# A change to a kernel

A Trainium2 kernel in Tile for eight cores. Each change is traced through the code before it is run; then its result is given, and at the end why.

## The inputs

From the reference program:

~~~python
D_MODEL = 1024
BATCH = 1
SEQ = 512
DEPTH = 1
D_PLE = 256
M_HEADS = 4
M_QK = 128
M_V = 256
M_WIDTH = M_HEADS * M_V
M_CHUNK = 64
CONV_W = 4
A_HEADS = 8
A_DH = 64
A_WIDTH = A_HEADS * A_DH
IDX_HEADS = 8
IDX_DH = 64
TOPK_MAX = 256
Q_BLOCK = 128
REL_BUCKETS = 32
REL_MAX_DIST = 128
D_MIX = M_WIDTH + A_WIDTH
EPS = 1e-6
PROJ_SIZES = [
    M_HEADS * M_QK,
    M_HEADS * M_QK,
    M_WIDTH,
    M_WIDTH,
    M_WIDTH,
    2 * M_HEADS,
    A_WIDTH,
    A_WIDTH,
    A_WIDTH,
    A_WIDTH,
    IDX_HEADS * IDX_DH,
    IDX_DH,
    IDX_HEADS,
]
PROJ_TOTAL = int(sum(PROJ_SIZES))
SPLIT_POINTS = [int(v) for v in np.cumsum(PROJ_SIZES)[:-1]]
kernel_name = "hybrid_mlstm_dsa_parallel_heads"
_drawn_inputs = setup_float32
def setup_float32(seed: int = 0) -> dict:
    key = jax.random.key(0)
    ks = jax.random.split(key, 16)
    f32 = jnp.float32
    x = jax.random.normal(ks[0], (BATCH, SEQ, D_MODEL), f32)
    p = jax.random.normal(ks[1], (DEPTH, BATCH, SEQ, D_PLE), f32)
    w_in = jax.random.normal(ks[2], (DEPTH, D_MODEL, PROJ_TOTAL), f32) * D_MODEL ** -0.5
    i_bias = 0.1 * jax.random.normal(ks[3], (DEPTH, M_HEADS), f32)
    f_bias = jnp.linspace(3.0, 6.0, M_HEADS, dtype=f32)[None] + 0.1 * jax.random.normal(ks[4], (DEPTH, M_HEADS), f32)
    b_gate = jnp.concatenate([i_bias, f_bias], axis=-1)
    conv_w = jax.random.normal(ks[5], (DEPTH, CONV_W, 2 * M_HEADS * M_QK), f32) * CONV_W ** -0.5
    w_out = jax.random.normal(ks[6], (DEPTH, D_MIX, D_MODEL), f32) * D_MIX ** -0.5
    norm_in = 1.0 + 0.1 * jax.random.normal(ks[7], (DEPTH, D_MODEL), f32)
    m_norm = 1.0 + 0.1 * jax.random.normal(ks[8], (DEPTH, M_WIDTH), f32)
    rel_bias = 0.5 * jax.random.normal(ks[9], (REL_BUCKETS, A_HEADS), f32)
    w_ple = jax.random.normal(ks[10], (DEPTH, D_PLE, D_MODEL), f32) * D_PLE ** -0.5
    w_ple_gate = jax.random.normal(ks[11], (DEPTH, D_MODEL, D_MODEL), f32) * D_MODEL ** -0.5
    norm_final = 1.0 + 0.1 * jax.random.normal(ks[12], (D_MODEL,), f32)
    return {"x": x, "p": p, "w_in": w_in, "b_gate": b_gate, "conv_w": conv_w, "w_out": w_out,
            "norm_in": norm_in, "m_norm": m_norm, "rel_bias": rel_bias, "w_ple": w_ple,
            "w_ple_gate": w_ple_gate, "norm_final": norm_final}
def setup_float32(seed=0):
    import zlib
    import numpy as np
    out = dict(_drawn_inputs(seed))
    spreads = {}
    factors = {}
    for name, (base, spread) in spreads.items():
        noise = np.random.default_rng([zlib.crc32(name.encode()), seed]).standard_normal(out[name].shape)
        drawn = base * np.exp(spread * noise) if base else spread * noise
        out[name] = __import__('jax').numpy.asarray(drawn.astype(out[name].dtype))
    for name, factor in factors.items():
        out[name] = (out[name] * factor).astype(out[name].dtype)
    return out
def setup_inputs():
    return {k: jnp.asarray(v).astype(jnp.bfloat16) for k, v in setup_float32(0).items()}
~~~

## The kernel

This version passes the check below.

~~~python
import math
import numpy as np
from concourse import mybir
import concourse.bass as bass
from concourse.libnrt import PhysicalAddress, logical_to_physical_core_id
from concourse.replica_groups import get_cc_xor_peer_info
f32 = mybir.dt.float32
bf = mybir.dt.bfloat16
ALU = mybir.AluOpType
AF = mybir.ActivationFunctionType
AX = mybir.AxisListType
ET = mybir.EngineType
CORES = ("core_a", "core_b", "hbm")
EPS = 1e-6
BIG = 1e30
GRP = [list(range(8))]
def input_shard_spec():
    return {"p": (None, None, CORES, None), "x": (None, CORES, None), "m_norm": (None, CORES)}
def _bf16(a):
    import ml_dtypes
    return np.ascontiguousarray(a.astype(ml_dtypes.bfloat16))
def _constants():
    p = np.arange(128)
    rowsel = np.zeros((12, 4, 128))
    for i in range(4):
        for part in range(3):
            rowsel[part * 4 + i, i, :] = 1.0
    dist = np.maximum(511 - np.arange(1024), 0)
    lg = np.log(np.maximum(dist, 1).astype(np.float32) / np.float32(16))
    large = 16 + (lg / np.float32(math.log(8.0)) * np.float32(16)).astype(np.int32)
    bucket = np.where(dist < 16, dist, np.minimum(large, 31))
    onehot = (np.arange(32)[:, None] == bucket[None, 320:576]).astype(np.float64)
    onehot[31, :] -= 1.0
    half = p // 64
    t = p % 64
    mask = np.zeros((8, 128, 256))
    for c in range(8):
        s = half[:, None] * 256 + np.arange(256)[None, :]
        mask[c] = np.where(s <= (c * 64 + t)[:, None], 0.0, -BIG)
    return _bf16(onehot), _bf16(mask), _bf16(rowsel.reshape(12, 512))
def kernel(tc, ins, outs):
    nc = tc.nc
    V, S, G, T = nc.vector, nc.scalar, nc.gpsimd, nc.tensor
    oh_np, mask_np, rs_np = _constants()
    oh_d = nc.inline_tensor(oh_np, name="k_oh")
    mask_d = nc.inline_tensor(mask_np, name="k_mask")
    rs_d = nc.inline_tensor(rs_np, name="k_rs")
    win = ins["w_in"][0]
    x_d = ins["x"][0]
    with tc.sbuf_pool(name="sb", bufs=1) as sb, \
            tc.sbuf_pool(name="wk", bufs=2) as wk, \
            tc.psum_pool(name="ps", bufs=4) as ps, \
            tc.tile_pool(name="dr", bufs=1, space=bass.MemoryType.DRAM) as drp:
        def mm_tile(shape, dt=f32, name="mm"):
            return ps.tile(shape, dt, name=name, tag="mm", bufs=3)
        def ms_tile(shape, dt=f32, name="ms"):
            return ps.tile(shape, dt, name=name, tag="ms", bufs=1)
        def lg_tile(shape, dt=f32, name="lg"):
            return ps.tile(shape, dt, name=name, tag="lg", bufs=4)
        def st(shape, name, dt=bf):
            return sb.tile(shape, dt, name=name)
        def dma(out, in_):
            return nc.sync.dma_start(out=out, in_=in_)
        def wload(tile_ap, off, n, k0=0, k1=8):
            return dma(tile_ap, win[128 * k0:128 * k1, bass.ds(off, n)].rearrange("(k p) n -> p k n", p=128))
        ikr = st([128, 8, 64], "ikr")
        uT = st([128, 8, 512], "uT")
        uTv = uT[:].rearrange("p k (r t) -> p k r t", r=8)
        qr = st([128, 8, 64], "qr")
        kr = st([128, 9, 512], "kr")
        vr = st([128, 8, 4, 64], "vr")
        azr = st([128, 8, 64], "azr")
        hr = st([128, 8, 2, 64], "hr")
        mxr = st([1, 8, 64], "mxr")
        g8r = st([128, 9, 8], "g8r", f32)
        qkx = st([128, 2, 512], "qkx")
        evs = [st([128, 8, 256], "ev%d" % f) for f in range(2)]
        wrm = st([128, 512], "wrm")
        V.memset(wrm[:], 0.0)
        ones_b = st([128, 128], "ones_b")
        G.memset(ones_b[:], 1.0)
        ident_t = st([128, 128], "ident")
        G.affine_select(out=ident_t[:], in_=ones_b[:], pattern=[[-1, 128]], compare_op=ALU.is_equal, fill=0.0, base=0, channel_multiplier=1)
        ident = ident_t[:]
        def after(inst, dep):
            tc.add_manual_dep(inst.ins, dep.ins.name, mybir.DependencyInfo(mybir.DependencyClass.Sync, mybir.DependencyReason.DATA), reason="queue order")
        with tc.manual_schedule(engines={ET.PE, ET.Activation, ET.DVE, ET.Pool, ET.SP}), \
                tc.collective(replica_groups=GRP, shared_outs=[ikr[:], uT[:], qr[:], kr[:], vr[:], azr[:], hr[:], mxr[:], qkx[:], g8r[:]] + [e[:] for e in evs], sems=13) as cc:
            s_ik, s_u, s_q, s_k, s_v, s_z, s_h, s_m, s_x, s_l, s_g, *s_os = cc.sems
            local = nc.gpsimd.remote_dma_broadcast_local_sem_inc
            def bc(*a, **k):
                return cc.remote_dma_broadcast_einops(*a, local_sem=s_l, **k)
            def token():
                return G.memset(tokt[:], 0.0)
            pair_t = st([128, 2, 64], "pair_b")
            G.affine_select(out=pair_t[:], in_=ones_b[:].rearrange("p (a b) -> p a b", a=2), pattern=[[0, 2], [-1, 64]], compare_op=ALU.is_equal, fill=0.0, base=0, channel_multiplier=1)
            G.affine_select(out=pair_t[:], in_=pair_t[:], pattern=[[0, 2], [-1, 64]], compare_op=ALU.not_equal, fill=1.0, base=-64, channel_multiplier=1)
            pair = st([128, 128], "pair", f32)
            G.tensor_copy(pair[:], pair_t[:].rearrange("p a b -> p (a b)"))
            ceps1 = st([128, 1], "ceps1", f32)
            G.memset(ceps1[:], EPS)
            iqbd = st([128, 4, 2, 64], "iqbd")
            G.memset(iqbd[:], 0.0)
            V.memset(qr[:], 0.0)
            x2 = st([128, 512], "x2")
            dma(x2[:], x_d.rearrange("t (d f) -> d t f", d=2))
            gn8 = st([8, 128], "gn8")
            nc.sync.dma_start(out=gn8[:], in_=ins["norm_in"][0].rearrange("(k p) -> k p", p=128))
            wik = st([128, 8, 72], "wik")
            S.dma_start(out=wik[:], in_=win[:, 6664:6736].rearrange("(k p) n -> p k n", p=128))
            wiq = st([128, 8, 512], "wiq")
            for q in range(4):
                dma(wiq[:, 2 * q:2 * q + 2, :], win[256 * q:256 * q + 256, 6152:6664].rearrange("(k p) n -> p k n", p=128))
            pid = nc.sync.partition_id()
            head = pid // 2
            wif = st([128, 8, 8], "wif")
            dma(wif[:], win[:, 4096:4104].rearrange("(k p) n -> p k n", p=128))
            maskc = st([128, 256], "maskc")
            dma(maskc[:], mask_d[bass.ds(pid, 1), :, :].rearrange("a p f -> (a p) f"))
            oh = st([32, 256], "oh")
            dma(oh[:], oh_d[:, :])
            rb = st([32, 8], "rb")
            dma(rb[:], ins["rel_bias"][:, :])
            bg = st([128, 8], "bg")
            dma(bg[:], ins["b_gate"][0:1, :].to_broadcast([128, 8]))
            w2 = st([128, 8, 128], "w2")
            wload(w2[:, 0:4, 0:64], pid * 64 + 4104, 64, 0, 4)
            wload(w2[:, 0:4, 64:128], pid * 64 + 4616, 64, 0, 4)
            S.preload_act_table_set("natural_log_exp_and_others")
            tokt = st([128, 1], "tokt", f32)
            delta = pair_t[:, 0, :]
            gpid = nc.gpsimd.partition_id()
            ghead = gpid // 2
            Lx = st([128, 129], "Lx", f32)
            G.memset(Lx[:, 0:1], 3e38)
            mrg = st([128, 130], "mrg", f32)
            G.memset(mrg[:, 129:130], -0.1 * BIG)
            def warm(n):
                wp = mm_tile([128, 512], name="wp")
                for _ in range(n):
                    T.matmul(wp[:], lhsT=wrm[:, 0:128], rhs=wrm[:], start=True, stop=True)
            warm(5)
            tp = mm_tile([128, 4, 2, 64], bf, name="tp")
            for c in range(4):
                T.transpose(tp[:, c, :, :].rearrange("p a b -> p (a b)"), x2[:, 128 * c:128 * c + 128], ident)
            ssq = st([128, 1], "ssq", f32)
            sqj = st([128, 512], "sqj")
            S.activation(out=sqj[:], in_=x2[:], func=AF.Square, accum_out=ssq[:])
            gcp = mm_tile([128, 8], bf, name="gcp")
            T.transpose(gcp[:], gn8[:], ident[0:8, 0:8])
            gcol = st([128, 8], "gcol", f32)
            V.tensor_copy(gcol[:], gcp[:])
            xg = st([128, 8, 64], "xg")
            V.tensor_tensor(out=xg[:].rearrange("p (d c) t -> p c d t", d=2), in0=tp[:], in1=gcol[:].rearrange("p (d c) -> p c d", d=2).unsqueeze(3).broadcast_to([128, 4, 2, 64]), op=ALU.mult)
            ssp = ms_tile([128, 64], name="ssp")
            T.matmul(ssp[:], lhsT=ssq[:].broadcast_to([128, 128]), rhs=pair[:, 0:64], start=True, stop=True)
            rstd = st([128, 64], "rstd", f32)
            S.activation(out=rstd[:], in_=ssp[:], func=AF.Ln, scale=1.0 / 1024, bias=ceps1[:])
            S.activation(out=rstd[:], in_=rstd[:], func=AF.Exp, scale=-0.5)
            warm(3)
            uTo = st([128, 8, 64], "uTo")
            for hf in range(2):
                V.tensor_tensor(out=uTo[:, 4 * hf:4 * hf + 4, :], in0=xg[:, 4 * hf:4 * hf + 4, :], in1=rstd[:].unsqueeze(1).broadcast_to([128, 4, 64]), op=ALU.mult)
            ikp = mm_tile([128, 64], name="ikp")
            for k in range(8):
                for d in range(2):
                    T.matmul(ikp[64 * d:64 * d + 64, :], lhsT=wik[:, k, 0:64], rhs=uTo[:, k, :], start=k == 0, stop=k == 7)
            iko = st([128, 64], "iko")
            S.activation(out=iko[:], in_=ikp[:], func=AF.Copy)
            n_ik = bc(ikr[:], iko[:], remote_sem=s_ik, repeat="R p f -> S p R f")
            n_u = bc(uTv, uTo[:], remote_sem=s_u, repeat="R p k f -> S p k R f")
            tok_u = token()
            cc.wait_inc(s_ik, n_ik, acquire=[ikr[:]])
            cc.wait_inc(s_u, n_u, acquire=[uT[:]])
            iwp = ms_tile([128, 4], name="iwp")
            for k in range(8):
                for d in range(2):
                    T.matmul(iwp[64 * d:64 * d + 64, :], lhsT=uTo[:, k, :], rhs=wik[:, k, 64 + d::2], start=k == 0, stop=k == 7)
            iqp = mm_tile([128, 4, 64], name="iqp")
            for k in range(8):
                for j in range(4):
                    T.matmul(iqp[:, j, :], lhsT=wiq[:, k, 128 * j:128 * j + 128], rhs=uTo[:, k, :], start=k == 0 and j == 0, stop=k == 7, skip_group_check=True)
            gp = mm_tile([64, 8], name="gp")
            for k in range(8):
                T.matmul(gp[:], lhsT=uTo[:, k, :], rhs=wif[:, k, :], start=k == 0, stop=k == 7)
            iws = st([128, 4], "iws", f32)
            V.tensor_scalar(out=iws[:], in0=iwp[:], scalar1=float(64 ** -0.5 * 8 ** -0.5), scalar2=None, op0=ALU.mult)
            wsel = st([128, 4, 64], "wsel")
            V.tensor_tensor(out=wsel[:], in0=delta.unsqueeze(1).broadcast_to([128, 4, 64]), in1=iws[:].unsqueeze(2).broadcast_to([128, 4, 64]), op=ALU.mult)
            V.memset(evs[0][:], 0.0)
            S.activation(out=iqbd[0:64, :, 0, :], in_=iqp[0:64], func=AF.Copy)
            S.activation(out=iqbd[64:128, :, 1, :], in_=iqp[64:128], func=AF.Copy)
            g8o = st([64, 8], "g8o", f32)
            S.activation(out=g8o[:], in_=gp[:], func=AF.Copy)
            for arm in tc.SwitchCoreId([ET.Pool], n=128):
                par = arm.logical & 1
                n_g = bc(g8r[64 * par:64 * par + 64, 1 - par:9 - par, :], g8o[:], remote_sem=s_g, repeat="R p f -> S p R f")
            cc.wait_inc(s_g, n_g, acquire=[g8r[:]])
            after(wload(w2[:, 4:8, 0:64], pid * 64 + 4104, 64, 4, 8), tok_u)
            wload(w2[:, 4:8, 64:128], pid * 64 + 4616, 64, 4, 8)
            wv = st([128, 8, 192], "wv")
            for k0 in (0, 4):
                wload(wv[:, k0:k0 + 4, 0:128], pid * 128 + 1024, 128, k0, k0 + 4)
                wload(wv[:, k0:k0 + 4, 128:192], pid * 64 + 5128, 64, k0, k0 + 4)
            po = st([64, 256], "po")
            dma(po[:], ins["p"][0, 0])
            small = st([5, 128], "small")
            dma(small[0:4, :], ins["conv_w"][0][:, bass.ds(head * 128 + (pid % 2) * 512, 128)])
            dma(small[4:5, :], ins["m_norm"][:, :])
            rsl = st([12, 4, 128], "rsl")
            dma(rsl[:].rearrange("p a b -> p (a b)"), rs_d[:, :])
            wz = st([128, 8, 128], "wz")
            wload(wz[:], pid * 128 + 3072, 128)
            wqk = st([128, 8, 128], "wqk")
            wload(wqk[:], head * 128 + (pid % 2) * 512, 128)
            w3 = st([128, 8, 64], "w3")
            wload(w3[:], pid * 64 + 5640, 64)
            wo_ = st([128, 8, 128], "wo_")
            wload(wo_[:], pid * 128 + 2048, 128)
            bdr = drp.tile([8, 256], bf, name="bdr")
            bias = st([128, 4, 640], "bias")
            b0 = bdr[:]
            wple = st([128, 2, 1024], "wple")
            wout = st([128, 12, 1024], "wout")
            wg = st([128, 8, 1024], "wg")
            gfin = st([128, 512], "gfin")
            sel_t = st([128, 2, 2, 64], "sel")
            G.affine_select(out=sel_t[:], in_=ones_b[:].unsqueeze(1).broadcast_to([128, 2, 128]).rearrange("p j (a b) -> p j a b", a=2), pattern=[[-64, 2], [0, 2], [-1, 64]], compare_op=ALU.is_equal, fill=0.0, base=0, channel_multiplier=1)
            sel = sel_t[:].rearrange("p j a b -> p j (a b)")
            ones_f = st([128, 128], "ones_f", f32)
            G.memset(ones_f[:], 1.0)
            tri_t = st([128, 128], "tri", f32)
            G.affine_select(out=tri_t[:], in_=ones_f[:], pattern=[[1, 128]], compare_op=ALU.is_ge, fill=0.0, base=0, channel_multiplier=-1)
            zer = st([128, 512], "zer", f32)
            G.memset(zer[:], 0.0)
            swap_t = st([128, 128], "swap", f32)
            G.affine_select(out=swap_t[:], in_=zer[:, 0:128], pattern=[[-1, 128]], compare_op=ALU.not_equal, fill=1.0, base=64, channel_multiplier=1)
            G.affine_select(out=swap_t[:], in_=swap_t[:], pattern=[[-1, 128]], compare_op=ALU.not_equal, fill=1.0, base=-64, channel_multiplier=1)
            flip_t = st([128, 128], "flip")
            G.affine_select(out=flip_t[:], in_=zer[:, 0:128], pattern=[[1, 128]], compare_op=ALU.not_equal, fill=1.0, base=-63, channel_multiplier=1)
            G.affine_select(out=flip_t[:], in_=flip_t[:], pattern=[[1, 128]], compare_op=ALU.not_equal, fill=1.0, base=-191, channel_multiplier=1)
            flip, tri, swap = flip_t[:], tri_t[:], swap_t[:]
            mhalf = st([128, 1], "mhalf", f32)
            G.memset(mhalf[:], -0.5)
            pad = st([128, 515], "pad")
            G.memset(pad[:, 0:3], 0.0)
            qkscale = st([128, 1], "qkscale", f32)
            G.memset(qkscale[0:64], 0.125)
            G.memset(qkscale[64:128], 1.0)
            c1e18 = st([128, 1], "c1e18", f32)
            G.memset(c1e18[:], 1e-18)
            ceps = st([128, 1], "ceps", f32)
            G.memset(ceps[:], float(math.log(EPS)))
            k256 = st([1, 128], "k256")
            G.memset(k256[:], 256.0)
            G.memset(bias[:], 0.0)
            G.memset(evs[1][:], 0.0)
            rel = st([128, 4, 512], "rel")
            for j in range(4):
                qk = lg_tile([128, 512], name="qk")
                T.matmul(qk[:], lhsT=iqbd[:, j, :, :], rhs=ikr[:], start=True, stop=True)
                if j % 2 == 0:
                    S.activation(out=rel[:, j, :], in_=qk[:], func=AF.Relu)
                else:
                    V.tensor_scalar(out=rel[:, j, :], in0=qk[:], scalar1=0.0, scalar2=None, op0=ALU.max)
            scp = mm_tile([128, 256], name="scp")
            for j in range(4):
                for hf in range(2):
                    T.matmul(scp[64 * hf:64 * hf + 64, :], lhsT=wsel[:, j, :], rhs=rel[:, j, 256 * hf:256 * hf + 256], start=j == 0, stop=j == 3)
            sc0 = st([128, 256], "sc0", f32)
            V.tensor_tensor(out=sc0[:], in0=scp[:], in1=maskc[:], op=ALU.add)
            scw = st([128, 256], "scw", f32)
            marks = []
            def topk(r0, r1):
                for r in range(r0, r1):
                    src = sc0 if r == 0 else scw
                    marks.append(V.max(out=Lx[:, 1 + 8 * r:9 + 8 * r], in_=src[:]))
                    if r < 15:
                        V.match_replace(out=scw[:], in_to_replace=Lx[:, 1 + 8 * r:9 + 8 * r], in_values=src[:], imm_value=-3e38)
            topk(0, 6)
            bsb = st([8, 256], "bsb")
            bp = mm_tile([8, 256], name="bp")
            T.matmul(bp[:], lhsT=rb[:], rhs=oh[:], start=True, stop=True)
            S.activation(out=bsb[:], in_=bp[:], func=AF.Copy)
            def proj(w, name, m=128):
                pt = mm_tile([m, 512], name=name)
                for k in range(8):
                    T.matmul(pt[:], lhsT=w[:, k, :], rhs=uT[:, k, :], start=k == 0, stop=k == 7)
                return pt
            def wpart(t, name, a, b):
                return dma(t[:, a:b, :], ins[name][0][128 * a:128 * b, :].rearrange("(k p) n -> p k n", p=128))
            p2 = proj(w2, "p2")
            qkT = st([128, 512], "qkT")
            gi = st([128, 4, 2], "gi", f32)
            G.tensor_tensor(out=gi[:].unsqueeze(3), in0=g8r[:, 1::2, :].rearrange("p i (a h) -> p i a h", a=2)[:, :, :, bass.ds(ghead, 1)],
                            in1=bg[:].rearrange("p (a h) -> p a h", a=2)[:, :, bass.ds(ghead, 1)].unsqueeze(1).broadcast_to([128, 4, 2, 1]), op=ALU.add)
            fabs = st([128, 4], "fabs", f32)
            S.activation(out=fabs[:], in_=gi[:, :, 1], func=AF.Abs)
            S.activation(out=fabs[:], in_=fabs[:], func=AF.Exp, scale=-1.0)
            lf = st([128, 4], "lf", f32)
            S.activation(out=lf[:], in_=gi[:, :, 1], func=AF.Relu, scale=-1.0)
            S.activation(out=fabs[:], in_=fabs[:], func=AF.Ln, bias=1.0)
            G.tensor_tensor(out=lf[:], in0=lf[:], in1=fabs[:], op=ALU.add)
            pl = st([128, 3], "pl", f32)
            G.tensor_copy(pl[:, 0:1], lf[:, 0:1])
            for q in (1, 2):
                G.tensor_tensor(out=pl[:, q:q + 1], in0=pl[:, q - 1:q], in1=lf[:, q:q + 1], op=ALU.add)
            pvs = [lg_tile([128, 192], name="pv") for _ in range(4)]
            def pvmm(k0, k1):
                for k in range(k0, k1):
                    for i in range(4):
                        T.matmul(pvs[i][:], lhsT=uT[:, k, 128 * i:128 * i + 128], rhs=wv[:, k, :], start=k == 0, stop=k == 7)
            bp_ = ms_tile([128, 4], name="bcum")
            pvmm(0, 1)
            T.matmul(bp_[:], lhsT=tri, rhs=lf[:], start=True, stop=False, skip_group_check=True)
            T.matmul(bp_[:, 1:4], lhsT=ones_f[:], rhs=pl[:], start=False, stop=True, skip_group_check=True)
            ab = st([128, 2, 4], "ab", f32)
            S.activation(out=ab[:, 1, :], in_=bp_[:], func=AF.Copy, scale=-1.0)
            S.activation(out=qkT[:], in_=p2[:], func=AF.Copy, scale=qkscale[:])
            qs = qkT[0:64, :].rearrange("p (s f) -> p s f", s=8)
            G.tensor_tensor(out=ab[:, 0, :], in0=gi[:, :, 0], in1=ab[:, 1, :], op=ALU.subtract)
            abv = ab[:, 0, :]
            parts = st([128, 3, 4], "parts")
            res = st([128, 2, 4], "res", f32)
            G.tensor_copy(parts[:, 0, :], abv)
            G.tensor_tensor(out=res[:, 0, :], in0=abv, in1=parts[:, 0, :], op=ALU.subtract)
            G.tensor_copy(parts[:, 1, :], res[:, 0, :])
            G.tensor_tensor(out=res[:, 1, :], in0=res[:, 0, :], in1=parts[:, 1, :], op=ALU.subtract)
            G.tensor_copy(parts[:, 2, :], res[:, 1, :])
            for arm in tc.SwitchCoreId([ET.Pool], n=128):
                par = arm.logical & 1
                hs = slice(64 * par, 64 * par + 64)
                n_q = bc(qr[hs], qs, remote_sem=s_q, rearrange="R p S f -> S p R f")
                n_k = bc(kr[hs, 1 - par:9 - par, :], qkT[64:128, :], remote_sem=s_k, repeat="R p f -> S p R f")
            cc.wait_inc(s_q, n_q, acquire=[qr[:]])
            cc.wait_inc(s_k, n_k, acquire=[kr[:]])
            lnc = st([128, 4], "lnc", f32)
            G.tensor_scalar(out=lnc[:], in0=ab[:, 0, :], scalar1=float(math.log(128 ** -0.5)), scalar2=None, op0=ALU.add)
            dma(bdr[:], bsb[:])
            pvmm(1, 6)
            trp = ms_tile([12, 128], bf, name="trp")
            T.transpose(trp[:], parts[:].rearrange("p a b -> p (a b)"), ident)
            trs = st([12, 128], "trs")
            S.activation(out=trs[:], in_=trp[:], func=AF.Copy)
            pvmm(6, 8)
            rw = mm_tile([128, 4, 128], name="rw")
            for i in range(4):
                T.matmul(rw[:, i, :], lhsT=rsl[:, i, :], rhs=trs[:], start=True, stop=True)
            vm = st([128, 4, 192], "vm")
            for i in range(4):
                vm_i = S.activation(out=vm[:, i, :], in_=pvs[i][:], func=AF.Copy)
            n_v = bc(vr[:], vm[:, :, 128:192], remote_sem=s_v, repeat="R p a f -> S p R a f")
            cc.wait_inc(s_v, n_v, acquire=[vr[:]])
            colp = ms_tile([128, 16], bf, name="colp")
            T.transpose(colp[:, 0:5], small[:, :], ident[0:5, 0:5])
            cols = st([128, 5], "cols", f32)
            S.activation(out=cols[:], in_=colp[:, 0:5], func=AF.Copy)
            diag = st([128, 4, 128], "diag")
            G.tensor_tensor(out=diag[:], in0=ident.unsqueeze(1).broadcast_to([128, 4, 128]),
                            in1=cols[:, 0:4].unsqueeze(2).broadcast_to([128, 4, 128]), op=ALU.mult)
            mn4 = st([128, 1], "mn4", f32)
            G.tensor_scalar(out=mn4[:], in0=cols[:, 4:5], scalar1=0.5, scalar2=None, op0=ALU.mult)
            M = st([128, 512], "M", f32)
            V.tensor_tensor_scan(out=M[:], data0=rw[:].rearrange("p a b -> p (a b)"), data1=zer[:], initial=0.0, op0=ALU.max, op1=ALU.max)
            mcs = st([128, 4], "mcs", f32)
            for c in range(4):
                dma(mcs[:, c:c + 1], M[0:1, 128 * c:128 * c + 128])
            topk(6, 16)
            for d in range(2):
                i_ = dma(bias[64 * d:64 * d + 64, :, bass.ds(pid * 64, 192)], bass.AP(tensor=b0.tensor, offset=b0.offset + 256 * d, ap=[[1, 64], [512, 4], [1, 192]]))
                if d == 0:
                    after(i_, vm_i)
            wpart(wout, "w_out", 8, 10)
            E = st([128, 4, 512], "E")
            for i in range(4):
                S.activation(out=E[:, i, 128 * i:512], in_=M[:, 128 * i:512], func=AF.Exp, scale=-1.0, bias=lnc[:, i:i + 1])
                dsl = E[:, i, 128 * i:128 * i + 128]
                G.affine_select(out=dsl, in_=dsl, pattern=[[1, 128]], compare_op=ALU.is_ge, fill=0.0, base=0, channel_multiplier=-1)
            nmc = st([128, 4], "nmc", f32)
            G.tensor_tensor(out=nmc[:], in0=mcs[:], in1=ab[:, 1, :], op=ALU.add)
            S.preload_act_table_set("silu_and_others")
            pz = lg_tile([128, 512], name="pz")
            for k in range(8):
                T.matmul(pz[:], lhsT=wz[:, k, :], rhs=uT[:, k, :], start=k == 0, stop=k == 7)
            pT = st([128, 2, 64], "pT")
            ptp = mm_tile([128, 2, 64], bf, name="ptp")
            for k in range(2):
                T.transpose(ptp[:, k, :], po[:, 128 * k:128 * k + 128], ident[0:64, 0:64])
            pq = proj(wqk, "pmq")
            S.activation(out=pad[:, 3:515], in_=pq[:], func=AF.Copy)
            sz = st([128, 512], "sz")
            S.activation(out=sz[:], in_=pz[:], func=AF.Silu)
            S.activation(out=pT[:], in_=ptp[:], func=AF.Copy)
            szm = st([128, 512], "szm")
            G.tensor_scalar(out=szm[:], in0=sz[:], scalar1=mn4[:], scalar2=None, op0=ALU.mult)
            p3 = mm_tile([128, 256], name="p3")
            for k in range(8):
                for d in range(2):
                    T.matmul(p3[64 * d:64 * d + 64, :], lhsT=w3[:, k, :], rhs=uT[:, k, 256 * d:256 * d + 256], start=k == 0, stop=k == 7)
            pc = mm_tile([128, 512], name="pc")
            for j in range(4):
                T.matmul(pc[:], lhsT=diag[:, j, :], rhs=pad[:, j:j + 512], start=j == 0, stop=j == 3)
            azT = st([64, 512], "azT")
            for d in range(2):
                S.activation(out=azT[:, 256 * d:256 * d + 256], in_=p3[64 * d:64 * d + 64, :], func=AF.Copy)
            qko = st([128, 512], "qko")
            qko_i = S.activation(out=qko[:], in_=pc[:], func=AF.Silu)
            azs = azT[:].rearrange("p (s f) -> p s f", s=8)
            for arm in tc.SwitchCoreId([ET.Pool], n=128):
                par = arm.logical & 1
                peer = get_cc_xor_peer_info(arm.logical, 1, node_id_4=arm.node_id_4)
                cc.remote_dma(qkx[:, par, :], qko[:], remote_sem=s_x, pid=peer.peer_pid, routing_id=peer.peer_routing_id, dma_engine_mask=peer.peer_dma_mask, local_sem=s_l)
                n_z = bc(azr[64 * par:64 * par + 64], azs, remote_sem=s_z, rearrange="R p S f -> S p R f")
                G.tensor_copy(qkx[:, par, :], qko[:])
            after(wpart(wout, "w_out", 10, 12), qko_i)
            for a in (0, 2):
                wpart(wout, "w_out", a, a + 2)
            for dh in range(2):
                dma(gfin[64 * dh:64 * dh + 64, :], ins["norm_final"][512 * dh:512 * dh + 512].unsqueeze(0).to_broadcast([64, 512]))
            wpart(wple, "w_ple", 0, 2)
            cc.wait_inc(s_x, 16, acquire=[qkx[:]])
            cc.wait_inc(s_z, n_z, acquire=[azr[:]])
            qm, km = qkx[:, 0, :], qkx[:, 1, :]
            poo = proj(wo_, "poo")
            to = st([128, 512], "to")
            S.activation(out=to[:], in_=poo[:], func=AF.Tanh, scale=0.5)
            azp = st([128, 4, 64], "azp")
            for d in range(2):
                sl = slice(64 * d, 64 * d + 64)
                S.activation(out=azp[sl], in_=azr[sl, d::2, :], func=AF.Tanh, scale=0.5)
            S.preload_act_table_set("natural_log_exp_and_others")
            emc = st([128, 4], "emc", f32)
            S.activation(out=emc[:], in_=nmc[:], func=AF.Exp, scale=-2.0, bias=ceps[:])
            ms = ms_tile([128, 512], name="misc")
            lsw, dcol, rsb = ms[:, 0:129], ms[:, 144:148], ms[:, 160:416].rearrange("p (j t) -> p j t", j=4)
            lgs = []
            def lgmm(j):
                lg = lg_tile([128, 512], name="lg")
                T.matmul(lg[:], lhsT=qr[:, 2 * j:2 * j + 2, :], rhs=kr[:, 2 * j + 1, :], start=True, stop=False, skip_group_check=True)
                T.matmul(lg[:], lhsT=flip, rhs=bias[:, j, 128:640], start=False, stop=False, skip_group_check=True)
                lgs.append(lg)
            def mkmm(j):
                for d in range(2):
                    T.matmul(lgs[j][:, 256 * d:256 * d + 256], lhsT=sel[:, d, :], rhs=msk[:], start=False, stop=True, skip_group_check=True)
            PT = st([128, 4, 512], "PT")
            def stmm(i, dst):
                T.matmul(dst, lhsT=km[:, 128 * i:128 * i + 128], rhs=qm[:, 128 * i:512], start=True, stop=True, skip_group_check=True)
            def ptmul(i, src):
                V.tensor_tensor(out=PT[:, i, 128 * i:512], in0=src, in1=E[:, i, 128 * i:512], op=ALU.mult)
            st0 = mm_tile([128, 512], name="st0")
            lgmm(0)
            stmm(0, st0[:])
            T.matmul(lsw, lhsT=swap, rhs=Lx[:], start=True, stop=True, skip_group_check=True)
            ptmul(0, st0[:])
            thr = st([128, 1], "thr", f32)
            V.tensor_tensor(out=mrg[:, 0:129], in0=lsw[:, 128::-1], in1=Lx[:], op=ALU.min)
            V.reduce_max(out=thr[:], in_=mrg[:], axis=AX.X)
            msk = st([128, 256], "msk")
            V.tensor_scalar(out=msk[:], in0=sc0[:], scalar1=thr[:], scalar2=-BIG, op0=ALU.is_lt, op1=ALU.mult)
            st1 = mm_tile([128, 384], name="st1")
            stmm(1, st1[:])
            ptmul(1, st1[:])
            st2 = mm_tile([128, 384], name="st2")
            stmm(2, st2[:, 0:256])
            stmm(3, st2[:, 256:384])
            ptmul(2, st2[:, 0:256])
            ptmul(3, st2[:, 256:384])
            lgmm(1)
            mkmm(0)
            mkmm(1)
            gt = st([128, 512], "gt")
            for f in range(2):
                fs = slice(256 * f, 256 * f + 256)
                G.tensor_scalar(out=gt[:, fs], in0=to[:, fs], scalar1=1.0, scalar2=None, op0=ALU.add)
                G.tensor_tensor(out=gt[:, fs], in0=gt[:, fs], in1=szm[:, fs], op=ALU.mult)
            feat = st([128, 12, 64], "feat")
            Ps = []
            hold = {}
            sm4 = st([128, 4], "sm4", f32)
            def rmax(j):
                nmx = wk.tile([128, 1], f32, name="nmx", bufs=4)
                V.reduce_max(out=nmx[:], in_=lgs[j][:], axis=AX.X, negate=True)
                P = wk.tile([128, 512], bf, name="P", bufs=4)
                S.activation(out=P[:], in_=lgs[j][:], func=AF.Exp, bias=nmx[:], accum_out=sm4[:, j:j + 1])
                Ps.append(P)
            def transp(j):
                pt_ = mm_tile([128, 4, 128], bf, name="ptp2")
                for c in range(4):
                    T.transpose(pt_[:, c, :], Ps[j][:, 128 * c:128 * c + 128], ident)
                hold[j] = pt_
            def evac(j, eng):
                pts = wk.tile([128, 4, 128], bf, name="pts", bufs=4)
                if eng is S:
                    S.activation(out=pts[:], in_=hold[j][:], func=AF.Copy)
                else:
                    V.tensor_copy(pts[:], hold[j][:])
                hold[j] = pts
            def av(j):
                for d in range(2):
                    h = 2 * j + d
                    for c in range(4):
                        T.matmul(haT[64 * d:64 * d + 64, j, :], lhsT=vr[:, h, c, :], rhs=hold[j][:, c, 64 * d:64 * d + 64], start=c == 0, stop=c == 3)
            hg = st([128, 8, 2, 64], "hg")
            nums = []
            def nummm(f):
                num = mm_tile([128, 256], name="num")
                lo, hi = 256 * f, 256 * f + 256
                for i in range(2 * f + 2):
                    a = max(lo, 128 * i)
                    T.matmul(num[:, a - lo:256], lhsT=vm[:, i, 0:128], rhs=PT[:, i, a:hi], start=i == 0, stop=i == 2 * f + 1, skip_group_check=True)
                nums.append(num)
            def amul(f):
                return V.tensor_tensor(out=hg[:, 4 * f:4 * f + 4, 0, :], in0=nums[f][:].rearrange("p (s f) -> p s f", s=4), in1=gt[:, 256 * f:256 * f + 256].rearrange("p (s f) -> p s f", s=4), op=ALU.mult)
            def nsq(f):
                S.activation(out=hg[:, 4 * f:4 * f + 4, 1, :], in_=nums[f][:].rearrange("p (s f) -> p s f", s=4), func=AF.Square)
            nummm(0)
            lgmm(2)
            nummm(1)
            nsq(0)
            rmax(0)
            for c in range(4):
                for i in range(c + 1):
                    T.matmul(dcol[:, c:c + 1], lhsT=PT[:, i, 128 * c:128 * c + 128], rhs=ones_b[:, 0:1], start=i == 0, stop=i == c, skip_group_check=True)
            nsq(1)
            dnc = st([128, 4], "dnc", f32)
            S.activation(out=dnc[:], in_=dcol, func=AF.Square, scale=float(EPS ** 0.5))
            mkmm(2)
            rmax(1)
            amul(0)
            mxc = st([128, 4], "mxc")
            V.scalar_tensor_tensor(out=mxc[:], in0=emc[:], scalar=float(EPS * math.exp(56.0)), in1=dnc[:], op0=ALU.min, op1=ALU.max)
            mxp = mm_tile([1, 4, 128], bf, name="mxp")
            for c in range(4):
                T.transpose(mxp[:, c, :], mxc[:, c:c + 1], ident)
            amul(1)
            mxs = st([1, 512], "mxs")
            mxs_i = V.tensor_copy(mxs[:], mxp[:].rearrange("p a b -> p (a b)"))
            lgmm(3)
            mkmm(3)
            transp(0)
            evac(0, S)
            rmax(2)
            n_h = bc(hr[:].rearrange("p r a f -> p r (a f)"), hg[:].rearrange("p s a f -> p s (a f)"), remote_sem=s_h, rearrange="R p S f -> S p R f")
            n_m = bc(mxr[:], mxs[:].rearrange("p (s f) -> p s f", s=8), remote_sem=s_m, rearrange="R p S f -> S p R f")
            G.tensor_scalar(out=azp[:], in0=azp[:], scalar1=1.0, scalar2=0.5, op0=ALU.add, op1=ALU.mult)
            for d in range(2):
                sl = slice(64 * d, 64 * d + 64)
                G.tensor_tensor(out=azp[sl], in0=azp[sl], in1=azr[sl, d::2, :], op=ALU.mult)
            after(wpart(wout, "w_out", 4, 6), mxs_i)
            wpart(wout, "w_out", 6, 8)
            for k in (0, 4, 2):
                wpart(wg, "w_ple_gate", k, k + 2)
            for k in (6, 7):
                wpart(wg, "w_ple_gate", k, k + 1)
            cc.wait_inc(s_h, n_h, acquire=[hr[:]])
            cc.wait_inc(s_m, n_m, acquire=[mxr[:]])
            haT = lg_tile([128, 4, 64], name="haT")
            ssm = lg_tile([128, 4, 64], name="ssm")
            rcp = st([128, 4], "rcp", f32)
            def recip(j):
                V.reciprocal(out=rcp[:, j:j + 1], in_=sm4[:, j:j + 1])
            def rsbmm(j):
                for d in range(2):
                    sl = slice(64 * d, 64 * d + 64)
                    T.matmul(rsb[sl, j, :], lhsT=rcp[sl, j:j + 1].broadcast_to([64, 64]), rhs=pair[sl, 0:64], start=True, stop=True, skip_group_check=True)
            recip(0)
            recip(1)
            rmax(3)
            transp(1)
            evac(1, V)
            rsbmm(0)
            rsbmm(1)
            av(0)
            transp(2)
            evac(2, V)
            recip(2)
            rsbmm(2)
            av(1)
            for e in range(2):
                T.matmul(ssm[:], lhsT=ones_b[:], rhs=hr[:, e::2, 1, :], start=e == 0, stop=False, skip_group_check=True)
            T.matmul(ssm[:], lhsT=k256[:], rhs=mxr[0:1, 0::2, :], start=False, stop=True, skip_group_check=True)
            transp(3)
            evac(3, V)
            recip(3)
            rsbmm(3)
            av(2)
            azq = st([128, 4, 64], "azq", f32)
            V.tensor_tensor(out=azq[:], in0=rsb, in1=azp[:], op=ALU.mult)
            av(3)
            rsm = st([128, 4, 64], "rsm", f32)
            S.activation(out=rsm[:], in_=ssm[:], func=AF.Ln, scale=1.0 / 256, bias=c1e18[:])
            S.activation(out=rsm[:], in_=rsm[:], func=AF.Exp, scale=-0.5)
            S.preload_act_table_set("exp_and_others")
            V.tensor_tensor(out=feat[:, 8:12, :], in0=haT[:], in1=azq[:], op=ALU.mult)
            for hh in range(2):
                V.tensor_tensor(out=feat[:, 4 * hh:4 * hh + 4, :].rearrange("p (h e) t -> p h e t", e=2), in0=hr[:, 4 * hh:4 * hh + 4, 0, :].rearrange("p (h e) t -> p h e t", e=2),
                                in1=rsm[:, 2 * hh:2 * hh + 2, :].unsqueeze(2).broadcast_to([128, 2, 2, 64]), op=ALU.mult)
            plp = mm_tile([128, 512], name="plp")
            for k in range(2):
                for dh in range(2):
                    T.matmul(plp[64 * dh:64 * dh + 64, :], lhsT=pT[:, k, :], rhs=wple[:, k, 512 * dh:512 * dh + 512], start=k == 0, stop=k == 1)
            hNs = [lg_tile([128, 256], name="hN") for _ in range(2)]
            def hnmm(f, ks, last=False):
                for k in ks:
                    for dh in range(2):
                        T.matmul(hNs[f][64 * dh:64 * dh + 64, :], lhsT=feat[:, k, :], rhs=wout[:, k, 512 * dh + 256 * f:512 * dh + 256 * f + 256], start=False, stop=last and k == ks[-1], skip_group_check=True)
            for f in range(2):
                T.matmul(hNs[f][:], lhsT=ident, rhs=x2[:, 256 * f:256 * f + 256], start=True, stop=False, skip_group_check=True)
            for f in range(2):
                hnmm(f, (8, 9, 10, 11))
            hnmm(0, tuple(range(8)), True)
            hb = st([128, 512], "hb")
            hTp = mm_tile([128, 4, 2, 64], bf, name="hTp")
            hT = st([128, 8, 64], "hT")
            hTv = hT[:].rearrange("p (d c) t -> p c d t", d=2)
            hnmm(1, tuple(range(5)))
            for f in range(2):
                S.activation(out=hb[:, 256 * f:256 * f + 256], in_=hNs[f][:], func=AF.Copy)
                for c in (2 * f, 2 * f + 1):
                    T.transpose(hTp[:, c, :, :].rearrange("p a b -> p (a b)"), hb[:, 128 * c:128 * c + 128], ident)
                V.tensor_copy(hTv[:, 2 * f:2 * f + 2], hTp[:, 2 * f:2 * f + 2])
                if f == 0:
                    hnmm(1, (5, 6, 7), True)
            pleh = st([128, 512], "pleh")
            S.activation(out=pleh[:], in_=plp[:], func=AF.Copy, scale=0.5)
            xp = st([128, 512], "xp", f32)
            for f in range(2):
                V.tensor_tensor(out=xp[:, 256 * f:256 * f + 256], in0=hNs[f][:], in1=pleh[:, 256 * f:256 * f + 256], op=ALU.add)
            gNs = [mm_tile([128, 256], name="gN") for _ in range(2)]
            for k in (0, 1, 4, 5, 2, 3, 6, 7):
                for f in range(2):
                    for dh in range(2):
                        T.matmul(gNs[f][64 * dh:64 * dh + 64, :], lhsT=hT[:, k, :], rhs=wg[:, k, 512 * dh + 256 * f:512 * dh + 256 * f + 256], start=k == 0, stop=k == 7)
            cc.wait_inc(s_l, 9 * local + 16, acquire_for_writing=[g8o[:], iko[:], uTo[:], qkT[:], vm[:], azT[:], qko[:], hg[:], mxs[:]], block_collective=True)
            hp = st([128, 512], "hp", f32)
            th = st([128, 512], "th")
            s2 = st([128, 2], "s2", f32)
            junk = st([128, 512], "junk")
            for f in range(2):
                fs = slice(256 * f, 256 * f + 256)
                S.activation(out=th[:, fs], in_=gNs[f][:], func=AF.Tanh, scale=0.5)
            for f in range(2):
                fs = slice(256 * f, 256 * f + 256)
                V.tensor_tensor(out=th[:, fs], in0=th[:, fs], in1=pleh[:, fs], op=ALU.mult)
                V.tensor_tensor(out=hp[:, fs], in0=th[:, fs], in1=xp[:, fs], op=ALU.add)
                S.activation(out=junk[:, fs], in_=hp[:, fs], func=AF.Square, scale=1.0 / 32, accum_out=s2[:, f:f + 1])
            s2p = ms_tile([128, 1], name="s2p")
            for f in range(2):
                T.matmul(s2p[:], lhsT=pair[:], rhs=s2[:, f:f + 1], start=f == 0, stop=f == 1)
            r2 = st([128, 1], "r2", f32)
            V.tensor_scalar(out=r2[:], in0=s2p[:], scalar1=EPS, scalar2=None, op0=ALU.add)
            G.tensor_tensor(out=r2[:], in0=r2[:], in1=mhalf[:], op=ALU.pow)
            on = st([128, 512], "on")
            for f in range(2):
                fs = slice(256 * f, 256 * f + 256)
                V.scalar_tensor_tensor(out=on[:, fs], in0=hp[:, fs], scalar=r2[:], in1=gfin[:, fs], op0=ALU.mult, op1=ALU.mult)
            for arm in tc.SwitchCoreId([ET.Pool]):
                rank = arm.logical % 8
                if rank == 0:
                    for f in range(2):
                        cc.wait_inc(s_os[f], 80, acquire=[evs[f][:]])
                else:
                    peer = get_cc_xor_peer_info(arm.logical, rank, node_id_4=arm.node_id_4)
                    for f in range(2):
                        cc.remote_dma(evs[f][:, rank, :], on[:, 256 * f:256 * f + 256], remote_sem=s_os[f], pid=peer.peer_pid, routing_id=peer.peer_routing_id, dma_engine_mask=peer.peer_dma_mask)
            ov = outs[0][0].rearrange("(r t) d -> t r d", t=64)
            S.dma_start(out=outs[0][0][0:64, :].rearrange("t (d f) -> d t f", d=2), in_=on[:])
            for f in range(2):
                for dh in range(2):
                    (nc.sync, S)[dh].dma_start(out=ov[:, 1:8, 512 * dh + 256 * f:512 * dh + 256 * f + 256], in_=evs[f][64 * dh:64 * dh + 64, 1:8, :])
~~~

## The check

Each version is built for the chip and then run in the instruction-level simulator with its race detector on. The run must end, and the outputs must be finite and agree with the reference within bounds. A version can fail by a data race, a semaphore race, a deadlock, NaN or inf, wrong values, a read of memory that it has not written, or a refusal by the build. The simulator fills memory that was never written with NaN and refuses most reads of bytes that still belong to an earlier tile. Tile gives a tile its slot at its first write; tiles of one tag take their slots in the order in which the code first writes them, while other ready work may be reordered; a deadlock over slots is found when the kernel is built.

## Change 1, to the kernel above

~~~diff
--- before.py
+++ after.py
@@ -102,6 +102,7 @@
             iqbd = st([128, 4, 2, 64], "iqbd")
             G.memset(iqbd[:], 0.0)
             V.memset(qr[:], 0.0)
+            V.memset(evs[1][:], 0.0)
             x2 = st([128, 512], "x2")
             dma(x2[:], x_d.rearrange("t (d f) -> d t f", d=2))
             gn8 = st([8, 128], "gn8")
@@ -135,6 +136,8 @@
             G.memset(Lx[:, 0:1], 3e38)
             mrg = st([128, 130], "mrg", f32)
             G.memset(mrg[:, 129:130], -0.1 * BIG)
+            bias = st([128, 4, 640], "bias")
+            G.memset(bias[:], 0.0)
             def warm(n):
                 wp = mm_tile([128, 512], name="wp")
                 for _ in range(n):
@@ -218,7 +221,6 @@
             wo_ = st([128, 8, 128], "wo_")
             wload(wo_[:], pid * 128 + 2048, 128)
             bdr = drp.tile([8, 256], bf, name="bdr")
-            bias = st([128, 4, 640], "bias")
             b0 = bdr[:]
             wple = st([128, 2, 1024], "wple")
             wout = st([128, 12, 1024], "wout")
@@ -253,8 +255,6 @@
             G.memset(ceps[:], float(math.log(EPS)))
             k256 = st([1, 128], "k256")
             G.memset(k256[:], 256.0)
-            G.memset(bias[:], 0.0)
-            G.memset(evs[1][:], 0.0)
             rel = st([128, 4, 512], "rel")
             for j in range(4):
                 qk = lg_tile([128, 512], name="qk")
@@ -277,7 +277,7 @@
                     marks.append(V.max(out=Lx[:, 1 + 8 * r:9 + 8 * r], in_=src[:]))
                     if r < 15:
                         V.match_replace(out=scw[:], in_to_replace=Lx[:, 1 + 8 * r:9 + 8 * r], in_values=src[:], imm_value=-3e38)
-            topk(0, 6)
+            topk(0, 7)
             bsb = st([8, 256], "bsb")
             bp = mm_tile([8, 256], name="bp")
             T.matmul(bp[:], lhsT=rb[:], rhs=oh[:], start=True, stop=True)
@@ -289,6 +289,7 @@
                 return pt
             def wpart(t, name, a, b):
                 return dma(t[:, a:b, :], ins[name][0][128 * a:128 * b, :].rearrange("(k p) n -> p k n", p=128))
+            warm(4)
             p2 = proj(w2, "p2")
             qkT = st([128, 512], "qkT")
             gi = st([128, 4, 2], "gi", f32)
@@ -363,9 +364,8 @@
             M = st([128, 512], "M", f32)
             V.tensor_tensor_scan(out=M[:], data0=rw[:].rearrange("p a b -> p (a b)"), data1=zer[:], initial=0.0, op0=ALU.max, op1=ALU.max)
             mcs = st([128, 4], "mcs", f32)
-            for c in range(4):
-                dma(mcs[:, c:c + 1], M[0:1, 128 * c:128 * c + 128])
-            topk(6, 16)
+            mcp = ms_tile([128, 4], name="mcp")
+            topk(7, 16)
             for d in range(2):
                 i_ = dma(bias[64 * d:64 * d + 64, :, bass.ds(pid * 64, 192)], bass.AP(tensor=b0.tensor, offset=b0.offset + 256 * d, ap=[[1, 64], [512, 4], [1, 192]]))
                 if d == 0:
@@ -376,8 +376,6 @@
                 S.activation(out=E[:, i, 128 * i:512], in_=M[:, 128 * i:512], func=AF.Exp, scale=-1.0, bias=lnc[:, i:i + 1])
                 dsl = E[:, i, 128 * i:128 * i + 128]
                 G.affine_select(out=dsl, in_=dsl, pattern=[[1, 128]], compare_op=ALU.is_ge, fill=0.0, base=0, channel_multiplier=-1)
-            nmc = st([128, 4], "nmc", f32)
-            G.tensor_tensor(out=nmc[:], in0=mcs[:], in1=ab[:, 1, :], op=ALU.add)
             S.preload_act_table_set("silu_and_others")
             pz = lg_tile([128, 512], name="pz")
             for k in range(8):
@@ -386,7 +384,12 @@
             ptp = mm_tile([128, 2, 64], bf, name="ptp")
             for k in range(2):
                 T.transpose(ptp[:, k, :], po[:, 128 * k:128 * k + 128], ident[0:64, 0:64])
+            for c in range(4):
+                T.matmul(mcp[:, c:c + 1], lhsT=M[0:1, 128 * c:128 * c + 128], rhs=ones_f[0:1, 0:1], start=True, stop=True, skip_group_check=True)
             pq = proj(wqk, "pmq")
+            S.activation(out=mcs[:], in_=mcp[:], func=AF.Copy)
+            nmc = st([128, 4], "nmc", f32)
+            G.tensor_tensor(out=nmc[:], in0=mcs[:], in1=ab[:, 1, :], op=ALU.add)
             S.activation(out=pad[:, 3:515], in_=pq[:], func=AF.Copy)
             sz = st([128, 512], "sz")
             S.activation(out=sz[:], in_=pz[:], func=AF.Silu)
~~~

### Trace

1. Hunks in order.
 - `V.memset(evs[1][:], 0.0)` joins the Vector queue after the `qr` memset.
 - The `bias` tile (128×4×640 bf16) and its Pool memset move up, before `warm`.
 - The old `bias` tile line and the two late Pool memsets go.
 - `topk(0, 6)` becomes `topk(0, 7)`, and `topk(6, 16)` becomes `topk(7, 16)`.
 - `warm(4)` adds one tile of tag mm (3 slots) before `p2`.
 - Four SP DMAs into `mcs` go. Four fp32 matmuls into `mcp` (tag ms, 1 slot) and a ScalarE copy replace them. `nmc` moves below `pq`.

2. Memset of `evs[1]`. Each peer sends `cc.remote_dma(evs[f][:, rank, :], ...)` into rank 0. Can that land before the memset? On rank 0 the memset precedes the Vector writes of `uTo` in the queue, and `n_u = bc(uTv, uTo[:], ...)` waits for those writes. The Trainium skill's page on PSUM calls VectorE's queue strict FIFO, so a semaphore on the later write follows the memset. A peer's `on` depends on data gated by `cc.wait_inc(s_u, n_u, ...)`, which counts rank 0's broadcast. The chain is closed. The final DMAs on the other ranks read memset zeros and depend on the Vector write.

3. `bias`. Does any use precede the new definition or rebind the name? The uses are the two SP DMAs and `lgmm`; `bias=` elsewhere is only a keyword. The DMAs write columns pid·64 to pid·64+191: 0–191 for core 0, 448–639 for core 7, inside 640. The memset is a tracked write before them. The size is unchanged, so SBUF does not grow.

4. Top-k. r=0 reads `sc0`; r=1..6 read `scw` before the scan, r=7..15 after it. The columns of `Lx` run 1..8 for r=0, 49..56 for r=6 and 121..128 for r=15. All sixteen rounds occur once, with `match_replace` skipped only at r=15.

5. `warm(4)`. From iqp to pc, tag mm is first written in the order iqp, gp, scp, bp, wp, p2, rw, ptp, pq, p3, pc.
 - With three slots, wp follows gp, freed by the `g8o` copy.
 - p2 follows scp, freed by `sc0`, which needs only scp and `maskc`.
 - rw follows bp, freed by `bsb`.
 - ptp follows wp, which has no reader.
 - pq follows p2, freed by `qkT`; p3 follows rw, freed by the scan; pc follows pq, freed by `pad`.
 None of these readers waits for a later PE instruction. `wrm` was zeroed at the start, so nothing unwritten is read.

6. Tag ms: bcum, trp, colp, mcp, misc, s2p, one slot. `mcp` is first written after the ptp transposes. It needs colp freed by the `cols` copy, which precedes the E activations on ScalarE. `misc` is first written at `lsw`, after `mcp` is freed by `S.activation(out=mcs[:], in_=mcp[:], ...)`. Could the queues form a ring?
 - PE at mcp waits for the scan (Vector), `ones_f` (Pool) and `cols`. The scan waits for rw, earlier on PE, and `zer`.
 - ScalarE reaches `mcs` after the E activations, which need `M` and `lnc`.
 - Pool reaches `nmc` after the E `affine_select` calls, which need only E.
 - `pad` follows `mcs` and needs pq, right after mcp on PE.
 No edge points back.

7. Are the new operands legal? lhsT is `M[0:1, 128c:128c+128]` and rhs is `ones_f[0:1, 0:1]`, both fp32 in SBUF from partition 0, so K=1. The output is `[128, 1]` fp32 in PSUM; four columns take 16 bytes of one bank. Each matmul has start=True. By the PSUM page of the Trainium skill, that clears bits over the bank and not data, and no column accumulates afterwards, so columns 0..2 survive. The ScalarE read follows all four, so no bank is shared at one time.

8. Values. Element p of column c is M[0, 128c+p]·1.0, for c=0 M[0,0..127] and for c=3 M[0,384..511]: the same layout as the removed DMAs. Fp32 rounding through the array is not specified by the Trainium skill; `M` feeds only an exponent with a clamp, so a small error is harmless. Copy under the silu set is safe: the ScalarE page lists copy as filler in every set.

9. Removed waits. The `mcs` DMAs made SP wait for `M`. The following `bias` DMA keeps `after(i_, vm_i)` and its own dependence on `bdr`. The removed DMAs wrote only `mcs`. No `s_l` count changes: `9 * local + 16` counts remote sends, which are untouched.

10. Weighing. No fault was found. The riskiest new access is the four start=True matmuls in the single ms slot; the `mcs` copy, queued ahead of `pad` and long before `lsw`, closes it. The forecast is a pass, with residual doubt about builder rules not printed.

Verdict before the run: it passes the check (chance of passing: 88 in 100).

### Result

The version passed the check.

## Why change 1 passed

A near version read memory that it had not written, or went out of bounds:

~~~text
concourse.bass_interp.WorkerFailure: Worker process crashed during simulation: 1 (exit code 1), 2 (exit code 1), 3 (exit code 1), 4 (exit code 1), 5 (exit code 1), 6 (exit code 1), 7 (exit code 1), 8 (exit code 1)
Worker 1 raised RuntimeError: Attempt to read data for psum tensor mcp_903 (id: 26) accessed memory that's potentially conflicting with
- bcum_568 (line 57, id: 22)
- trp_868 (line 57, id: 23)
- colp_892 (line 57, 
~~~

From that version to this one:

~~~diff
--- before.py
+++ after.py
@@ -378,7 +378,4 @@
                 G.affine_select(out=dsl, in_=dsl, pattern=[[1, 128]], compare_op=ALU.is_ge, fill=0.0, base=0, channel_multiplier=-1)
             S.preload_act_table_set("silu_and_others")
-            S.activation(out=mcs[:], in_=mcp[:], func=AF.Copy)
-            nmc = st([128, 4], "nmc", f32)
-            G.tensor_tensor(out=nmc[:], in0=mcs[:], in1=ab[:, 1, :], op=ALU.add)
             pz = lg_tile([128, 512], name="pz")
             for k in range(8):
@@ -391,4 +388,7 @@
                 T.matmul(mcp[:, c:c + 1], lhsT=M[0:1, 128 * c:128 * c + 128], rhs=ones_f[0:1, 0:1], start=True, stop=True, skip_group_check=True)
             pq = proj(wqk, "pmq")
+            S.activation(out=mcs[:], in_=mcp[:], func=AF.Copy)
+            nmc = st([128, 4], "nmc", f32)
+            G.tensor_tensor(out=nmc[:], in0=mcs[:], in1=ab[:, 1, :], op=ALU.add)
             S.activation(out=pad[:, 3:515], in_=pq[:], func=AF.Copy)
             sz = st([128, 512], "sz")
~~~

The change replaces four DMAs into `mcs` with four matmuls into `mcp` and one ScalarE copy. The place most easily broken is the order of that copy against the matmuls.

`mcp = ms_tile([128, 4], name="mcp")` reserves nothing. As the stated Tile rule has it, a tile gets its slot at its first write, here the first of the four `T.matmul(mcp[:, c:c + 1], ...)`. Tag ms has one slot, used earlier by `bcum`, `trp` and `colp`. In this version `S.activation(out=mcs[:], in_=mcp[:], func=AF.Copy)` stands after the four matmuls and after `pq = proj(wqk, "pmq")`. So it reads bytes written under the name `mcp`, and the dependence is recorded.

The near version had the same copy, with `nmc`, right after `S.preload_act_table_set("silu_and_others")`, before the matmuls in the code. No earlier write existed for the read to depend on. Its message says the read of `mcp_903` conflicts with `bcum_568`, `trp_868` and `colp_892`, earlier tiles of tag ms; the printed list is cut off. The simulator's rule against reading bytes that belong to an earlier tile decides that failure. Moving the three lines below the matmuls is the whole printed difference. The single start=True columns do not accumulate, so the bank-wide clearing of bits does no harm (PSUM page).

On a chip. No chip run of this version is shown, and a pass in the simulator leaves that open.

The trace in hindsight. Step 7 decided it, with "The ScalarE read follows all four"; step 6 adds the slot order, `colp`, then `mcp`, then `misc`. Step 10 credits the copy's place ahead of `pad` and `lsw`, but the near run shows that its place after the matmuls matters first.

Step 8 is false in "`M` feeds only an exponent with a clamp": `M` is also read by the four `E` activations, which have no clamp. Only the `mcs` copy goes to `nmc` and the clamped `emc`. Step 6's list of tag ms leaves out `ssp` and `iwp`, which use the slot before `bcum`; both are read before `mcp` is written, so its conclusion stands.

The pass settles the doubt about builder rules in step 10, and shows the fp32 rounding left open in step 8 stays within the bounds in the simulator.

To carry over. When a DMA is replaced by matmuls into a PSUM tile of a one-slot tag, check that the code places the evacuating read after all the matmuls that write the bytes it reads, since a read placed before them has no earlier write to depend on.
